# A change to a kernel

A Trainium2 kernel in Tile. Each change is traced through the code before it is run; then its result is given, and at the end why.

## The inputs

From the reference program:

~~~python
D_MODEL = 1024
BATCH = 1
SEQ = 256
DEPTH = 1
CHUNK = 64
N_MEM = 256
EPS = 1e-6
SB_HEADS = 8
SB_HEAD_DIM = 64
SB_WIDTH = SB_HEADS * SB_HEAD_DIM
SB_Q_BLOCK = 128
GDN_HEADS = 4
GDN_HEAD_DIM = 128
GDN_WIDTH = GDN_HEADS * GDN_HEAD_DIM
CONV_WIDTH = 4
X_HEADS = 4
X_HEAD_DIM = D_MODEL // X_HEADS
PEER_HEADS = 8
PEER_KEYS = 128
PEER_EXPERTS = PEER_KEYS * PEER_KEYS
PEER_TOPK = 16
PEER_QDIM = 256
PEER_TOKEN_BLOCK = 128
IN_SPLIT_SIZES = (SB_WIDTH, SB_WIDTH, SB_WIDTH, GDN_WIDTH, GDN_WIDTH, GDN_WIDTH, GDN_WIDTH,
                  GDN_HEADS, GDN_HEADS, D_MODEL, D_MODEL)
IN_COLS = 3 * SB_WIDTH + 4 * GDN_WIDTH + 2 * GDN_HEADS + 2 * D_MODEL
GLA_HEADS = 4
GLA_DK = 128
GLA_DV = 128
GLA_LOWRANK = 16
GLA_TAU = 16.0
GLA_QK = GLA_HEADS * GLA_DK
GLA_V = GLA_HEADS * GLA_DV
SGU_GROUPS = 4
SGU_GROUP_DIM = 128
SGU_BLOCK = 128
SGU_W = SGU_GROUPS * SGU_GROUP_DIM
PEER_DKEY = 256
PEER_NKEYS = 128
PEER_EXPERTS_2 = PEER_NKEYS * PEER_NKEYS
def setup_inputs(seed=0):
    out = dict(first_inputs(seed))
    for name, value in second_inputs(seed + 1).items():
        if name != "x":
            out[name + "_2"] = value
    return out
def setup_inputs(seed=0):
    import zlib
    import numpy as np
    out = dict(_drawn_inputs(seed))
    spreads = {}
    factors = {'g_cross': 3.327,
     'g_mem': 2.79,
     'gla_norm_g_2': 67.424,
     'sgu_ln_g_2': 154.462,
     'sgu_ln_b_2': 156.218,
     'sgu_b_2': 74.261,
     'g_peer': 3.065,
     'norm2_g_2': 21.175}
    for name, (base, spread) in spreads.items():
        noise = np.random.default_rng([zlib.crc32(name.encode()), seed]).standard_normal(out[name].shape)
        drawn = base * np.exp(spread * noise) if base else spread * noise
        out[name] = __import__('jax').numpy.asarray(drawn.astype(out[name].dtype))
    for name, factor in factors.items():
        out[name] = (out[name] * factor).astype(out[name].dtype)
    return out
~~~

## The kernel

This version passes the check below. Parts that the changes do not touch are left out, as marked.

~~~python
from itertools import islice
import numpy as np
import concourse.bass as bass
from concourse import mybir
F32 = mybir.dt.float32
F32R = mybir.dt.float32r
BF16 = mybir.dt.bfloat16
I32 = mybir.dt.int32
U32 = mybir.dt.uint32
AF = mybir.ActivationFunctionType
ALU = mybir.AluOpType
AX = mybir.AxisListType
PSUM = bass.MemoryType.PSUM
DRAM = bass.MemoryType.DRAM
T = 256
D = 1024
EPS = 1e-6
NEG = -3.0e38
SM = {}
CT = {}
MIX = set()
RUNS = [(0, 1, 16), (1, 1, 8), (2, 1, 5), (3, 1, 4), (4, 1, 3), (5, 3, 2), (8, 8, 1)]
NC = 50
ORDER = (4, 5, 6, 7, 0, 1, 2, 3, 8, 9, 10, 11)
def _cols(w):
    k, c = w.shape
    return np.ascontiguousarray(w.reshape(k // 128, 128, c // 128, 128).transpose(2, 1, 0, 3))
def _rows(w):
    k, c = w.shape
    return np.ascontiguousarray(w.reshape(k // 256, 2, 128, c).transpose(0, 2, 1, 3))
def _vec(v):
    return np.ascontiguousarray(v.reshape(-1, 128).T)
def _rep(v):
    return np.ascontiguousarray(np.broadcast_to(v.reshape(1, -1), (128, v.size)))
def _consts():
    i = np.arange(128)
# ... lines 37 to 40 left out
    for _, na, nb in RUNS:
        for _ in range(na):
            starts.append(n)
            n += nb
    out = [
        ("ident", p == f),
        ("ones", np.ones((128, 128))),
        ("rev", same & (p > f)),
        ("iota", np.broadcast_to(f, (128, 128))),
        ("runs", np.broadcast_to(np.array(starts)[None, :], (128, 16))),
        ("pick", np.broadcast_to(np.arange(143)[None, :] == 15, (128, 143))),
        ("chunk", (np.arange(142)[None, :] - 14 == p // 64)),
    ]
# ... lines 54 to 62 left out
    for group in (out, mix):
        n = 0
        for name, a in group:
            CT[name] = (n, a.shape[1])
            n += a.shape[1]
        res.append(np.ascontiguousarray(np.concatenate([np.asarray(a, np.float32) for _, a in group], 1)))
    MIX.update(name for name, _ in mix)
    return res
def prepare(inp):
    a = {k: np.asarray(v) for k, v in inp.items()}
    s = {k: (v[0] if k not in ("x", "mem", "g_final", "final_g_2") else v) for k, v in a.items()}
    tr = lambda x: np.ascontiguousarray(x[0].reshape(T, 8, 128).transpose(2, 1, 0))
    o = dict(zip(("const", "masks"), _consts()))
# ... lines 76 to 132 left out
    def __init__(self, tiles):
        self.tiles = tiles
    def __getitem__(self, k):
        return self.tiles[k // 4][:, k % 4, :]
class Blocks:
    def __init__(self, half):
        self.half = half
    def __getitem__(self, k):
        return self.half[k // 4][:, k % 4 * 128:k % 4 * 128 + 128]
def some(*gens):
    for g in gens:
        yield from g
def drain(g):
    for _ in g:
        pass
def weave(a, b):
    for _ in a:
        yield _
        v = next(b, None)
        if v is not None:
            yield v
    yield from b
def mix(a, b):
    credit = 0.0
    while True:
        if credit <= 0:
            v = next(b, None)
            if v is None:
                yield from a
                return
        else:
            v = next(a, None)
            if v is None:
                yield from b
# ... lines 167 to 169 left out
class Norm:
    def __init__(self, make):
        self.make = make
    def __getattr__(self, name):
        if name not in ("rc", "rb"):
            raise AttributeError(name)
        make, self.make = self.make, None
        make(self)
        return self.__dict__[name]
class Net:
    SPARE = 1.8, 1.2, 1.2
    CONV = 0.8
    AHEAD = 45
    UP = 1.4
    GATES = 0.5, 0.2
    def __init__(self, tc, I, out, taps=None):
        self.tc, self.nc, self.I, self.out, self.taps = tc, tc.nc, I, out, taps
        self.fns, self.loaded = [], None
        self.early = []
    def tap(self, name, ap):
        if self.taps and name in self.taps:
            self.nc.sync.dma_start(self.taps[name], ap)
    def tapv(self, name, v):
        if self.taps and name in self.taps:
            for i, t in enumerate(v.tiles):
                self.nc.sync.dma_start(self.taps[name][:, 4 * i:4 * i + 4, :], t)
    def c(self, name, n=None):
        o, w = CT[name]
        if name in MIX:
            return self.masks[o // 1024][:, o % 1024:o % 1024 + w]
        return self.const[:, o:o + (n or w)]
    def s(self, name):
        o, w = SM[name]
        return self.small[:, o:o + w]
    def big(self, name, shape=(1024,), dt=F32):
        return self.pbig.tile([128] + list(shape), dt, tag="big", name=name)
    def bigs(self, name, n, dt=F32):
        return Vec([self.big(f"{name}{i}", (4, 256), dt) for i in range(n // 4)])
    def mm(self, name="mm"):
        return self.pps.tile([128, 512], F32, tag="mm", bufs=4, name=name)
    def ac(self, name="ac"):
        return self.pps.tile([128, 512], F32, tag="ac", bufs=4, name=name)
    def sm(self, name, n, dt=F32, bufs=1):
        return self.psm.tile([128, n], dt, tag=name, bufs=bufs, name=name)
    def split(self, hi, lo, src):
        self.nc.scalar.activation(hi, src, AF.Copy)
        self.nc.vector.tensor_tensor(lo, src, hi.bitcast(F32), ALU.subtract)
    def load(self, ap):
        raw = self.pw.tile([128, 1024], F32, tag="raw", bufs=RAW, name="raw")
        self.nc.sync.dma_start(raw, ap)
        return raw
    def weight(self, ap):
        raw = self.early.pop() if self.early else self.load(ap)
        wh, wl = [], []
        for i in range(2):
            wh.append(self.pw.tile([128, 512], F32R, tag="wh", bufs=HALF, name="wh"))
            wl.append(self.pw.tile([128, 512], F32R, tag="wl", bufs=HALF, name="wl"))
            self.split(wh[i], wl[i], raw[:, 512 * i:512 * i + 512])
        return Blocks(wh), Blocks(wl)
    def mm3(self, out, pairs):
        n = 3 * len(pairs)
        i = 0
        for ah, al, bh, bl in pairs:
            for l, r in ((ah, bh), (ah, bl), (al, bh)):
                self.nc.tensor.matmul(out, l, r, start=i == 0, stop=i == n - 1)
                i += 1
    def dense(self, w, n, act, use, cost=0.3):
        xh, xl = act
        for ct in range(n):
            wh, wl = self.weight(w[ct].rearrange("p k c -> p (k c)"))
            if ct % 2 == 0:
                ps = self.mm()
            o = ps[:, (ct % 2) * 256:(ct % 2) * 256 + 256]
            self.mm3(o, [(wh[k], wl[k], xh[k], xl[k]) for k in range(8)])
            if ct % 2 == 1 or ct == n - 1:
                use(ct // 2, ps if ct % 2 == 1 else ps[:, :256])
            yield -self.spare
    def dense_half(self, w, n, act, use):
        xh, xl = act
        for cp in range(n):
            wh, wl = self.weight(w[cp].rearrange("p a k c -> p (a k c)"))
            ps = self.mm()
            for a in range(2):
                self.mm3(ps[:, a * 256:a * 256 + 256],
                         [(wh[4 * a + k], wl[4 * a + k], xh[k], xl[k]) for k in range(4)])
            use(cp, ps)
            yield -self.spare
# ... lines 257 to 259 left out
        ps = [self.mm(), self.mm()]
# ... lines 261 to 274 left out
        nc, ts, tt = self.nc, self.nc.vector.tensor_scalar, self.nc.vector.tensor_tensor
# ... lines 276 to 287 left out
    def spread(self, cols, n, out=None):
        nc = self.nc
        dg = self.big("dg", (8, 128))
        nc.vector.tensor_tensor(dg[:, 0:n, :], self.c("ident").unsqueeze(1).broadcast_to([128, n, 128]),
                                cols.unsqueeze(2).broadcast_to([128, n, 128]), ALU.mult)
        res = []
        for b in range(0, n, 4):
            m = min(4, n - b)
            ps = self.ac("spread")
            nc.tensor.matmul(ps[:, 0:m * 128], self.c("ones"), dg[:, b:b + m, :], start=True, stop=True)
            res.append(ps)
        return res
    def begin(self, x, g, name, stats=True):
        def make(N):
            y = N.work[:, 512:768]
            self.nc.vector.tensor_tensor(y, N.sq[:, 0:256], N.sq[:, 256:512], ALU.add)
            ss = self.ac("ss")
            for th in range(2):
                self.colsum(ss, th, 2, y[:, 128 * th:128 * th + 128])
            v = self.sm("nv", 2)
            self.nc.vector.tensor_scalar(v, ss[:, 0:2], 1.0 / D, EPS, ALU.mult, ALU.add)
            N.rc = self.sm("rc", 2, bufs=3)
            self.rsqrt(N.rc, v, name)
            self.rows(N, name)
        N = Norm(make)
        N.x, N.g, N.sq, N.stats, N.name = x, g, None, stats, name
        N.work = self.big(f"{name}w") if stats else None
        N.act = Vec([]), Vec([])
        for i in range(2):
            N.act[0].tiles.append(self.big(f"{name}h{i}", (4, 256), F32R))
            N.act[1].tiles.append(self.big(f"{name}l{i}", (4, 256), F32R))
        return N
    def feed(self, N, cp):
        self.feed_halves(N, cp)
        if N.stats:
            self.feed_squares(N, cp)
    def feed_halves(self, N, cp):
        nc, x = self.nc, N.x
        for k in (2 * cp, 2 * cp + 1):
            h, l, gk = N.act[0][k], N.act[1][k], N.g[:, k:k + 1]
            if k % 2 == 0 or N.name == "xn":
                nc.scalar.activation(h, x[k], AF.Copy, scale=gk)
            else:
                nc.vector.tensor_scalar(h, x[k], gk, None, ALU.mult)
            nc.vector.scalar_tensor_tensor(l, x[k], gk, h.bitcast(F32), ALU.mult, ALU.subtract)
    def feed_squares(self, N, cp):
        nc = self.nc
        if N.sq is None:
            N.sq = N.work[:, 0:512]
        sq = N.work[:, 512:1024] if cp else N.sq
        nc.scalar.activation(sq.rearrange("p (a t) -> p a t", a=2), N.x.pair(2 * cp), AF.Square)
        if cp:
            nc.vector.tensor_tensor(N.sq, N.sq, sq, ALU.add)
    def norm(self, x, g, name, stats=True):
        N = self.begin(x, g, name, stats)
        for cp in range(4):
            self.feed(N, cp)
        return N
    def colsum(self, ps, c, n, x):
        o, w = CT["pick"]
        self.nc.tensor.matmul(ps[:, 0:128], x, self.const[:, o + 15 - c:o + 143 - c], start=c == 0, stop=c == n - 1)
    def rows(self, N, name):
        N.rb = self.sm("rb", 256, bufs=3)
        self.nc.scalar.activation(N.rb, self.spread(N.rc, 2)[0][:, 0:256], AF.Copy)
    def copies(self, v, N, scale=1.0):
        def use(cp, ps):
            dst = v.tiles[cp // 2][:, 2 * (cp % 2):2 * (cp % 2) + 2, :]
            self.scaled(dst, ps, N, scale)
        return use
    def scaled(self, dst, ps, N, scale=1.0, n=2):
        src = ps.rearrange("p (a t) -> p a t", a=n)
        rb = N.rb.unsqueeze(1).broadcast_to([128, n, 256])
        if scale == 1.0:
            self.nc.vector.tensor_tensor(dst, src, rb, ALU.mult)
        else:
            self.nc.vector.scalar_tensor_tensor(dst, src, scale, rb, ALU.mult, ALU.mult)
    def halves(self, name, n):
        return self.bigs(f"{name}h", n, F32R), self.bigs(f"{name}l", n, F32R)
    def act(self, y, name="xn"):
        h, l = [], []
        for i, t in enumerate(y.tiles):
            h.append(self.big(f"{name}h{i}", (4, 256), F32R))
            l.append(self.big(f"{name}l{i}", (4, 256), F32R))
            for k in range(0, 4, 2):
                self.split(h[i][:, k:k + 2, :], l[i][:, k:k + 2, :], t[:, k:k + 2, :])
        return Vec(h), Vec(l)
    def tables(self, which):
        nc = self.nc
        ld = mybir.InstLoadActFuncSet(name=nc.get_next_instruction_name(), act_func_set_id=which,
                                      engine=mybir.EngineType.Activation)
        nc.scalar.add_instruction(ld)
        for i in self.fns:
            self.after(ld, i)
        self.fns, self.loaded = [], ld
    def after(self, x, y):
        self.tc.add_manual_dep(x, y.name, mybir.DependencyInfo(mybir.DependencyClass.NoSync,
                                                               mybir.DependencyReason.DATA), reason="order")
    def fn(self, *args, **kw):
        i = self.nc.scalar.activation(*args, **kw).ins
        if self.loaded is not None:
            self.after(i, self.loaded)
        self.fns.append(i)
    def sb_attention(self, qk, v, o):
        nc = self.nc
        tt = nc.vector.tensor_tensor
        W = 384
# ... lines 394 to 434 left out
    def gdn(self, pads, z, ba, out, ready):
        nc = self.nc
        tt, ts = nc.vector.tensor_tensor, nc.vector.tensor_scalar
# ... lines 438 to 465 left out
        self.fn(w, w, AF.Exp, scale=-1.0)
# ... lines 467 to 475 left out
        ps = self.ac("gc")
# ... lines 477 to 519 left out
        self.fn(dm, dm, AF.Exp, scale=-1.0)
# ... lines 521 to 525 left out
        A = self.big("A", (8, 128))
# ... lines 527 to 540 left out
        vb, kb, kd = (self.big(n, (8, 128)) for n in ("vb", "kb", "kd"))
# ... lines 542 to 546 left out
                nc.tensor.transpose(px[:, j * 128:j * 128 + 128], Tm[:, 4 * b + j, :], self.c("ident"))
            nc.scalar.activation(P[:, 4 * b:4 * b + 4, :], px, AF.Copy)
        yield 2.3
        for s in (2, 4, 8, 16, 32):
            X = self.big("X", (8, 128))
# ... lines 552 to 581 left out
                        nc.tensor.transpose(pk_[:, j * 128:j * 128 + 128], pk(k, 4 * b + j), self.c("ident"))
                        nc.tensor.transpose(pv_[:, j * 128:j * 128 + 128], pk(v, 4 * b + j), self.c("ident"))
# ... lines 584 to 601 left out
        S = self.big("state", (4, 128))
        vn = self.big("vnew", (4, 128))
        for n in range(4):
            th, hf = n // 2, n % 2
            R = slice(64 * hf, 64 * hf + 64)
# ... lines 607 to 635 left out
            if hf == 1:
                rt = rq.rearrange("p (h c) -> p c h", c=2)[:, th, :]
                yield from self.head_out(po, th, z[:, th, :], [self.s("gdn_norm_g")] * 4, out, rt)
    def head_out(self, po, th, z, g, out, rq=None, half=False):
        nc = self.nc
        tt, ts = nc.vector.tensor_tensor, nc.vector.tensor_scalar
# ... lines 642 to 659 left out
        pt = self.ac("hot")
        for h in range(4):
            nc.tensor.transpose(pt[:, h * 128:h * 128 + 128], y[:, h, :], self.c("ident"))
# ... lines 663 to 674 left out
        half = lambda cp: (cp // 2, slice(2 * (cp % 2), 2 * (cp % 2) + 2))
# ... lines 676 to 678 left out
        def use_a(cp, ps):
            i, sl = half(cp)
            d = flat(gates.tiles[i][:, sl, :])
            stt(d, d, 1.0, ps, ALU.add, ALU.mult)
        def use_b(cp, ps):
            i, sl = half(cp)
            d = flat(gates.tiles[2 + i][:, sl, :])
            stt(d, d, 1.0, ps, ALU.add, ALU.mult)
            nc.vector.tensor_tensor(d, d, flat(gates.tiles[i][:, sl, :]), ALU.add)
            hi, lo = flat(m[0].tiles[i][:, sl, :]), flat(m[1].tiles[i][:, sl, :])
            nc.scalar.activation(hi, d, AF.Copy, scale=0.5)
            stt(lo, d, 0.5, hi.bitcast(F32), ALU.mult, ALU.subtract)
# ... lines 691 to 693 left out
    def add_x(self, N):
        def use(cp, ps):
            d = self.x[:, 2 * cp:2 * cp + 2, :].rearrange("p a t -> p (a t)")
            self.nc.vector.tensor_tensor(d, d, ps, ALU.add)
            self.feed(N, cp)
        return use
    def mixer1(self):
# ... lines 701 to 703 left out
        N = self.begin(self.X, self.s("g_mix"), "xn")
        xn = N.act
        for cp in range(4):
# ... lines 707 to 711 left out
        def use_g(cp, ps):
            for a in range(2):
                ct = ORDER[2 * cp + a]
                nc.vector.tensor_tensor(pads[ct // 3][:, ct % 3, 3:259], ps[:, a * 256:a * 256 + 256], N.rb, ALU.mult)
                ready.add(ct)
        ba = self.sm("ba", 16).rearrange("p (c n) -> p c n", c=2)
        ready = set()
        def use_ba(cp, ps):
            y = self.big("bat", (256,))[0:8]
            nc.vector.tensor_tensor(y, ps[0:8, 0:256], N.rb[0:8], ALU.mult)
            pt = self.ac("bat")
            for th in range(2):
                nc.tensor.transpose(pt[:, th * 8:th * 8 + 8], y[:, th * 128:th * 128 + 128], self.c("ident")[0:8, 0:8])
            nc.vector.tensor_copy(ba, pt[:, 0:16].rearrange("p (c n) -> p c n", c=2))
            ready.add("ba")
        def use_z(th, ps):
            self.fn(z[:, th, :], ps, AF.Silu, scale=N.rc[:, th:th + 1])
            if th == 1:
                ready.add("z")
        dg = self.dense([I["w_g"][c] for c in ORDER], 12, xn, use_g)
        next(dg)
        nc.sync.dma_start(self.const, I["const"])
        for cp in range(4):
            self.feed_squares(N, cp)
        for _ in range(3):
            next(dg)
        nc.scalar.dma_start(self.masks[0], I["masks"][:, 0:1024])
        nc.scalar.dma_start(self.masks[1], I["masks"][:, 1024:])
        og, osb = self.halves("og", 4), self.halves("osb", 4)
        gates = self.bigs("gate", 16)
        kv = {}
        def fill():
            for _ in dg:
# ... lines 745 to 751 left out
            yield from self.dense_tok(I["w_v"], xn, lambda th, ps: nc.scalar.activation(
                vs[:, th, :], ps, AF.Copy, scale=N.rc[:, th:th + 1]))
            yield from mix(self.sb_attention(qk, [vs[:, 0, :], vs[:, 1, :]], osb),
                           some(weave(self.dense(I["w_gate"], 16, xn, self.copies(gates, N)), self.memory_norm(kv)),
                                self.memory(kv)))
        drain(mix(self.gdn(pads, z, ba, og, ready), fill()))
        self.tables(EXP_TANH)
        N = self.begin(self.X, self.s("g_cross"), "hn")
        self.branches(gates, I["w_sbu"], osb, I["w_gdu"], og, I["w_mix"], N)
        self.tap("x1", self.x)
        return N, kv
    def memory_norm(self, kv):
        m = self.bigs("mem", 8)
        for i, t in enumerate(m.tiles):
            self.nc.sync.dma_start(t, self.I["memT"][:, 4 * i:4 * i + 4, :])
        N = kv["norm"] = self.begin(Rows(m), self.s("g_mem"), "mn")
        for cp in range(4):
            self.feed_halves(N, cp)
            yield 1.0
            self.feed_squares(N, cp)
            yield 0.6
    def memory(self, kv):
        nc, I, N = self.nc, self.I, kv["norm"]
        kv["k"] = kT = self.bigs("ckT", 8)
        yield from self.dense(I["w_ck"], 8, N.act, self.copies(kT, N))
        kv["v"] = v = [self.big(f"cvv{i}", (2, 512)) for i in range(2)]
        yield from self.memory_values(kv, 0)
    def memory_values(self, kv, c):
        N, v = kv["norm"], kv["v"][c]
        yield from self.dense_tok(self.I["w_cv"][c], N.act, lambda mc, ps: self.nc.scalar.activation(
            v[:, mc, :], ps, AF.Copy, scale=N.rc[:, mc:mc + 1]))
    def patterns(self):
        nc = self.nc
        self.iota4 = self.sm("iota4", 512, BF16).rearrange("p (i t) -> p i t", t=4)
        nc.vector.tensor_copy(self.iota4, self.c("iota").unsqueeze(2).broadcast_to([128, 128, 4]))
        self.iota16, self.runs16 = (self.sm(n, 256, BF16).rearrange("p (a r) -> p a r", a=16)
                                    for n in ("iota16", "runs16"))
        for y, x in ((self.iota16, self.c("iota", 16)), (self.runs16, self.c("runs"))):
            nc.vector.tensor_copy(y, x.unsqueeze(2).broadcast_to([128, 16, 16]))
    def cross(self, N, kv):
        nc, I, kT, v = self.nc, self.I, kv["k"], kv["v"]
        self.patterns()
        q = self.bigs("cxq", 8)
        oo = Vec([self.big(f"coh{i}", (4, 256), F32R) for i in range(2)]), \
            Vec([self.big(f"col{i}", (4, 256), F32R) for i in range(2)])
        pT = {}
        def weights(h):
            ps = self.ac("cs")
            for th in range(2):
                for kk in range(2):
                    nc.tensor.matmul(ps[:, th * 256:th * 256 + 256], q[2 * h + kk][:, th * 128:th * 128 + 128],
                                     kT[2 * h + kk], start=kk == 0, stop=kk == 1)
            st = self.sm("cst", 6, bufs=2)
            nc.vector.tensor_reduce(st[:, 0:2], ps.rearrange("p (c m) -> p c m", c=2), AX.X, ALU.max)
            nc.vector.tensor_scalar(st[:, 0:2], st[:, 0:2], -1.0, None, ALU.mult)
            p = self.big("cp", (2, 256))
            for th in range(2):
                self.fn(p[:, th, :], ps[:, th * 256:th * 256 + 256], AF.Exp, bias=st[:, th:th + 1],
                                     accum_out=st[:, 2 + th:3 + th])
            nc.vector.reciprocal(st[:, 4:6], st[:, 2:4])
            nc.vector.tensor_tensor(p, p, st[:, 4:6].unsqueeze(2).broadcast_to([128, 2, 256]), ALU.mult)
            pt = self.ac("cpt")
            for th in range(2):
                for mc in range(2):
                    nc.tensor.transpose(pt[:, mc * 256 + th * 128:mc * 256 + th * 128 + 128],
                                        p[:, th, mc * 128:mc * 128 + 128], self.c("ident"))
            pT[h] = self.big("pT", (2, 256))
            nc.scalar.activation(pT[h].rearrange("p a t -> p (a t)"), pt, AF.Copy)
        def head(h):
            po = self.ac("cpo")
            for dc in range(2):
                c0 = h * 256 + dc * 128
                for mc in range(2):
                    nc.tensor.matmul(po[:, dc * 256:dc * 256 + 256], v[c0 // 512][:, mc, c0 % 512:c0 % 512 + 128],
                                     pT[h][:, mc, :], start=mc == 0, stop=mc == 1)
            fl = lambda x: x.tiles[h // 2][:, 2 * (h % 2):2 * (h % 2) + 2, :].rearrange("p a t -> p (a t)")
            self.split(fl(oo[0]), fl(oo[1]), po)
        cq = self.copies(q, N, 1.0 / 16)
        def use(cp, ps):
            cq(cp, ps)
            weights(cp)
            if cp < 2:
                head(cp)
        drain(self.dense(I["w_cq"], 8, N.act, use))
        drain(self.memory_values(kv, 1))
        head(2)
        head(3)
        N = self.begin(self.X, self.s("g_peer"), "pn")
        drain(self.dense(I["w_co"], 8, oo, self.add_x(N)))
        self.tap("x2", self.x)
        return N
    def peer(self, N, g, wpq, sub, shared, u, v, gelu, final):
        nc, tc = self.nc, self.tc
        tt, ts = nc.vector.tensor_tensor, nc.vector.tensor_scalar
        self.spare = self.SPARE[1]
        xn = Vec([self.big(f"pxh{i}", (4, 256), F32R) for i in range(2)]), \
            Vec([self.big(f"pxl{i}", (4, 256), F32R) for i in range(2)])
        subs = [self.big(f"sub{i}") for i in range(1 if shared else 2)]
        for i, t in enumerate(subs):
            w = min(1024, sub.shape[1])
            nc.sync.dma_start(t[:, :w], sub[:, 1024 * i:1024 * i + w])
        if shared:
            key = lambda h, p: subs[0][:, p * 128:p * 128 + 128]
        else:
            key = lambda h, p: subs[h // 4][:, (h % 4 * 2 + p) * 128:(h % 4 * 2 + p) * 128 + 128]
        st = {(hq, th): self.big(f"S{hq}{th}", (8, 128)) for hq in range(2) for th in range(2)}
        work = [self.big(f"work{i}") for i in range(2)]
        def use_q(cp, ps):
            h = cp
            qf = self.big("pq", (512,))
            nc.scalar.activation(qf, ps, AF.Copy)
            for th in range(2):
                pz = self.ac("psc")
                for p in range(2):
                    nc.tensor.matmul(pz[:, p * 128:p * 128 + 128], qf[:, p * 256 + th * 128:p * 256 + th * 128 + 128],
                                     key(h, p), start=True, stop=True)
                nc.scalar.activation(st[h // 4, th][:, 2 * (h % 4):2 * (h % 4) + 2, :],
                                     pz[:, 0:256].rearrange("p (a n) -> p a n", a=2), AF.Copy,
                                     scale=N.rc[:, th:th + 1])
        sel2 = self.big("sel", (2, 3, 128))
        sel = [sel2[:, th] for th in range(2)]
        ids = self.sm("ids", 512, BF16).rearrange("p (c t) -> p c t", c=2)
        gate = self.sm("gate", 256)
        iota = self.c("iota")
        def route(hq, th):
            S = st[hq, th]
            tv = self.sm("tv", 128).rearrange("p (h q r) -> p h q r", h=4, q=2)
            ti = self.sm("ti", 128, U32).rearrange("p (h q r) -> p h q r", h=4, q=2)
            for a in range(8):
                h, p = a // 2, a % 2
                scr = self.sm("scr", 128, bufs=2)
                v0, v1 = tv[:, h, p, 0:8], tv[:, h, p, 8:16]
                nc.vector.max(v0, S[:, a, :])
                nc.vector.max_index(ti[:, h, p, 0:8], v0, S[:, a, :])
                nc.vector.match_replace(scr, v0, S[:, a, :], NEG)
                nc.vector.max(v1, scr)
                nc.vector.max_index(ti[:, h, p, 8:16], v1, scr)
                yield 1.1
            tf = self.sm("tf", 128).rearrange("p (h q r) -> p h q r", h=4, q=2)
# ... lines 891 to 893 left out
            for a, na, nb in RUNS:
                d = cand[:, :, off:off + na * nb].rearrange("p h (a b) -> p h a b", a=na)
                x = tv[:, :, 0, a:a + na].unsqueeze(3).broadcast_to([128, 4, na, nb])
                y = tv[:, :, 1, 0:nb].unsqueeze(2).broadcast_to([128, 4, na, nb])
                if na == 1:
                    d, x, y = d[:, :, 0, :], x[:, :, 0, :], y[:, :, 0, :]
# ... lines 900 to 903 left out
            w, dw = (self.sm(n, 64).rearrange("p (h a) -> p h a", h=4) for n in ("rw", "rdw"))
            nc.vector.scalar_tensor_tensor(w, tf[:, :, 0, :], 64.0, self.c("runs").unsqueeze(1).broadcast_to([128, 4, 16]),
                                           ALU.mult, ALU.add)
            nc.vector.tensor_copy(dw[:, :, 0:1], w[:, :, 0:1])
            tt(dw[:, :, 1:16], w[:, :, 1:16], w[:, :, 0:15], ALU.subtract)
            yield 1.4
            bv = self.sm("bv", 64).rearrange("p (h r) -> p h r", h=4)
            bp = self.sm("bp", 64, U32).rearrange("p (h r) -> p h r", h=4)
            for h in range(4):
                scr = self.sm("scr2", NC, bufs=2)
                nc.vector.max(bv[:, h, 0:8], cand[:, h, :])
                nc.vector.max_index(bp[:, h, 0:8], bv[:, h, 0:8], cand[:, h, :])
                nc.vector.match_replace(scr, bv[:, h, 0:8], cand[:, h, :], NEG)
                nc.vector.max(bv[:, h, 8:16], scr)
                nc.vector.max_index(bp[:, h, 8:16], bv[:, h, 8:16], scr)
                yield 0.7
            sl = slice(64 * hq, 64 * hq + 64)
            tt(sel[th][:, 2, sl].rearrange("p (h r) -> p h r", h=4), bv, bv[:, :, 0:1].broadcast_to([128, 4, 16]),
               ALU.subtract)
            bf = self.sm("bf", 64, BF16).rearrange("p (h r) -> p h r", h=4)
            nc.vector.tensor_copy(bf, bp)
            prod = work[0].rearrange("p (h a r) -> p h a r", h=4, a=16)
            half = work[1].bitcast(BF16)
            hot, low = (half[:, 1024 * i:1024 * i + 1024].rearrange("p (h a r) -> p h a r", h=4, a=16)
                        for i in range(2))
            over = lambda x: x.unsqueeze(2).broadcast_to([128, 4, 16, 16])
            each = lambda x: x.unsqueeze(3).broadcast_to([128, 4, 16, 16])
            tt(hot, over(bf), self.runs16.unsqueeze(1).broadcast_to([128, 4, 16, 16]), ALU.is_ge)
            yield 0.8
            tt(prod, hot, each(dw), ALU.mult)
            yield 1.1
            ex = self.sm("ex", 64)
# ... lines 936 to 942 left out
            nc.vector.tensor_copy(sel[th][:, 0, sl], ei[:, 0:64])
            tt(bf, bp, ei[:, 64:128].rearrange("p (h r) -> p h r", h=4), ALU.subtract)
            tt(hot, over(bf), self.iota16.unsqueeze(1).broadcast_to([128, 4, 16, 16]), ALU.is_equal)
            yield 1.0
            tt(low, hot, each(tf[:, :, 1, :]), ALU.mult)
            yield 1.1
            for n in (8, 4, 2):
# ... lines 950 to 952 left out
            if hq == 1:
                gt = sel[th][:, 2, :]
                nc.scalar.activation(gt, gt, AF.Exp)
                gt = gt.rearrange("p (h r) -> p h r", h=8)
                z = self.sm("gz", 8)
                nc.vector.tensor_reduce(z, gt, AX.X, ALU.add)
                nc.vector.reciprocal(z, z)
                tt(gt, gt, z.unsqueeze(2).broadcast_to([128, 8, 16]), ALU.mult)
                pt = self.ac("pid")
                for c in range(3):
                    nc.tensor.transpose(pt[:, c * 128:c * 128 + 128], sel[th][:, c, :], self.c("ident"))
                nc.vector.tensor_copy(ids[:, :, th * 128:th * 128 + 128],
                                      pt[:, 0:256].rearrange("p (c t) -> p c t", c=2))
                nc.vector.tensor_copy(gate[:, th * 128:th * 128 + 128], pt[:, 256:384])
                yield 1.0
        gd = self.pdram.tile([16, 128, 128, 16], F32, tag="gd", name="gd")
        def gates():
            for t0 in range(0, T, 4):
                if t0 % 16 == 0:
                    gs = [st[t0 // 16 % 2, i].rearrange("p a t -> p (a t)").rearrange("p (i t) -> p i t", t=16)
                          for i in range(2)]
                o2 = work[t0 // 4 % 2].rearrange("p (c t i) -> p c t i", c=2, t=4)
                oi, oj = o2[:, 0], o2[:, 1]
                hot = self.sm("hot", 1024, BF16, bufs=2).rearrange("p (c i t) -> p c i t", c=2, t=4)
                tt(hot, self.iota4.unsqueeze(1).broadcast_to([128, 2, 128, 4]),
                   ids[:, :, t0:t0 + 4].unsqueeze(2).broadcast_to([128, 2, 128, 4]), ALU.is_equal)
                nc.scalar.activation(oi, hot[:, 0].rearrange("p i t -> p t i"), AF.Copy)
                yield self.GATES[0]
                tt(oj.rearrange("p t j -> p j t"), hot[:, 1],
                   gate[:, t0:t0 + 4].unsqueeze(1).broadcast_to([128, 128, 4]), ALU.mult)
                pg = self.ac("pg")
                for t in range(4):
                    nc.tensor.matmul(pg[:, t * 128:t * 128 + 128], oj[:, t, :], oi[:, t, :], start=True, stop=True)
                pv = pg.rearrange("p (t i) -> p i t", t=4)
                for i in range(2):
                    nc.scalar.activation(gs[i][:, :, t0 % 16:t0 % 16 + 4], pv[:, 64 * i:64 * i + 64, :], AF.Copy)
                if t0 % 16 == 12:
                    for i in range(2):
                        nc.sync.dma_start(gd[t0 // 16, :, 64 * i:64 * i + 64, :], gs[i])
                yield self.GATES[1]
        hs = {}
        def up():
            for i0 in range(0, 128, 2):
                if i0 % 4 == 0:
                    hs[i0 // 4] = self.big("hid", (4, 256))
                ps = self.mm("ph")
                for a in range(2):
                    wh, wl = self.weight(u[i0 + a].rearrange("p k c -> p (k c)"))
                    self.mm3(ps[:, a * 256:a * 256 + 256],
                             [(wh[k], wl[k], xn[0][k], xn[1][k]) for k in range(8)])
                    if a == 1:
                        self.fn(hs[i0 // 4][:, i0 % 4:i0 % 4 + 2, :].rearrange("p a t -> p (a t)"), ps,
                                             gelu)
                    yield -self.UP
        dq = self.dense(wpq, 16, N.act, use_q)
        def normalized():
            for k in range(8):
                gk = g[:, k:k + 1]
                y = self.sm("pny", 256, bufs=2)
                nc.vector.scalar_tensor_tensor(y, self.X[k], gk, N.rb, ALU.mult, ALU.mult)
                self.split(xn[0][k], xn[1][k], y)
                yield 0.7
        gt = {}
        ops = {}
        def fetch(i0):
            for th in range(2):
                gt[i0, th] = self.big("gt", (8, 8, 16))
                nc.sync.dma_start(gt[i0, th], gd[8 * th:8 * th + 8, :, i0:i0 + 8, :].rearrange("g j i t -> j g i t"))
        def prep(i0):
            h = hs[i0 // 4]
            if i0 % 8 == 4 and i0 + 4 < 128:
                fetch(i0 + 4)
            for th in range(2):
                hv = h[:, :, 128 * th:128 * th + 128].rearrange("p i (g t) -> p i g t", g=8)
                gv = gt[i0 // 8 * 8, th][:, :, i0 % 8:i0 % 8 + 4, :].rearrange("p g i t -> p i g t")
                tt(hv, hv, gv, ALU.mult)
                yield
            ah, al = ops[i0] = self.big("dah", (4, 256), F32R), self.big("dal", (4, 256), F32R)
            for i in range(0, 4, 2):
                self.split(ah[:, i:i + 2, :], al[:, i:i + 2, :], h[:, i:i + 2, :])
                yield
        def chain():
            yield from normalized()
            yield from route(0, 0)
            yield from route(0, 1)
            yield from dq
            yield from route(1, 0)
            yield from route(1, 1)
            yield from gates()
            fetch(0)
            for _ in prep(0):
                yield 0.6
        for _ in range(8):
            next(dq)
        ug = up()
        drain(mix(chain(), some(dq, islice(ug, self.AHEAD * 2))))
        acc = [[self.ac("acc") for _ in range(2)] for _ in range(2)]
        gf = None
        def tokens():
            nc.sync.dma_start(gf, final)
            for th in range(2):
                for k in range(8):
                    nc.tensor.matmul(acc[th][k // 4][:, k % 4 * 128:k % 4 * 128 + 128],
                                     self.X[k][:, 128 * th:128 * th + 128], self.c("ident"), start=False, stop=False)
                    if k % 4 == 3:
                        yield
        xg = tokens()
        for i0 in range(0, 128, 4):
            pn = prep(i0 + 4) if i0 < 124 else iter(())
            ah, al = ops[i0]
            for i in range(4):
                wh, wl = self.weight(v[i0 + i])
                e = i0 + i
                for q in range(4):
                    th, dh = (q // 2, q % 2) if e == 127 else (q % 2, q // 2)
                    sl = slice(th * 128, th * 128 + 128)
                    for j, (l, r) in enumerate(((ah, wh), (ah, wl), (al, wh))):
                        nc.tensor.matmul(acc[th][dh], l[:, i, sl], r.half[dh],
                                         start=e == 0 and j == 0, stop=e == 127 and j == 2)
                next(ug, None)
                next(pn, None)
                if i0 >= 64:
                    if gf is None:
                        gf = self.big("gfin")
                    next(xg, None)
            drain(pn)
        return acc, gf
    def between(self, acc, gf):
        nc = self.nc
        tt, ts = nc.vector.tensor_tensor, nc.vector.tensor_scalar
        gg = self.sm("gg", 8)
        tt(gg, self.s("g_final"), self.s("norm1_g_2"), ALU.mult)
        xt = []
        for th in range(2):
            xt.append(self.big(f"xt{th}"))
            for dh in range(2):
                sl = slice(512 * dh, 512 * dh + 512)
                if dh:
                    nc.scalar.activation(xt[th][:, sl], acc[th][dh], AF.Copy)
                else:
                    nc.vector.tensor_copy(xt[th][:, sl], acc[th][dh])
        for cp in range(4):
            pt = self.mm("pot")
            for a in range(2):
                for th in range(2):
                    c = cp * 2 + a
                    nc.tensor.transpose(pt[:, a * 256 + th * 128:a * 256 + th * 128 + 128],
                                        xt[th][:, c * 128:c * 128 + 128], self.c("ident"))
            d = self.x[:, 2 * cp:2 * cp + 2, :].rearrange("p a t -> p (a t)")
            if cp % 2:
                nc.vector.tensor_copy(d, pt)
            else:
                nc.scalar.activation(d, pt, AF.Copy)
        N = self.norm(self.X, gg, "xn", stats=False)
        v, r = self.sm("bv4", 4), self.sm("br4", 4)
        for th in range(2):
# ... lines 1109 to 1119 left out
        R = Norm(None)
        R.rc = r1
        self.rows(R, "b1")
        def later(first):
            for k in range(8):
                i = nc.vector.scalar_tensor_tensor(self.X[k], self.X[k], self.s("g_final")[:, k:k + 1], R.rb,
                                                   ALU.mult, ALU.mult)
                self.after(i.ins, first)
        N.later = later
        return N
    def finish(self, acc, gf):
        nc = self.nc
        tt, ts = nc.vector.tensor_tensor, nc.vector.tensor_scalar
        for th in range(2):
            v, r = self.sm("fv", 3, bufs=2), self.sm("fr", 1, bufs=2)
            o = self.big("fino")
            for dh in range(2):
                sl = slice(512 * dh, 512 * dh + 512)
                y = self.big("bty", (512,))
                nc.scalar.activation(y, acc[th][dh], AF.Square, accum_out=v[:, dh:dh + 1])
# ... lines 1140 to 1150 left out
    def mixer2(self, N):
        nc, I = self.nc, self.I
        tt = nc.vector.tensor_tensor
# ... lines 1154 to 1179 left out
        G = AF.Gelu_apprx_tanh
# ... lines 1181 to 1206 left out
        def gla():
            tt(ks, ks, e, ALU.mult)
            yield 1.1
            S = None
            for n in range(4):
                th, hf = n // 2, n % 2
                R = slice(64 * hf, 64 * hf + 64)
# ... lines 1214 to 1225 left out
                S = Sn
# ... lines 1227 to 1262 left out
        def fill():
            rc = self.sm("rch", 2)
            nc.vector.tensor_scalar(rc, N.rc, 0.5, None, ALU.mult)
            def use_r(th, ps):
                self.fn(rh[:, th, :], ps, AF.Tanh, scale=rc[:, th:th + 1])
                nc.scalar.activation(rt[:, th, :], ps, AF.Copy, scale=N.rc[:, th:th + 1])
                nc.vector.scalar_tensor_tensor(rt[:, th, :], rh[:, th, :], 1.0, rt[:, th, :], ALU.add, ALU.mult)
                if th == 1:
                    ready.append("r")
            yield from self.dense_tok(I["w2_r"], n1, use_r)
            yield 1.2
# ... lines 1274 to 1278 left out
            yield from mix(sgu(), self.dense(I["w2_gate"], 16, n1, self.copies(gates, N)))
        drain(mix(gla(), fill()))
        self.loaded = None
        self.tapv("yb", yb)
        self.tap("x3", self.x)
        N = self.begin(self.X, self.s("norm2_g_2"), "pn")
# ... lines 1285 to 1287 left out
    def run(self, upto=99):
        tc, nc, I = self.tc, self.nc, self.I
        from contextlib import ExitStack
        with ExitStack() as es:
            keep = es.enter_context(tc.tile_pool(name="keep", bufs=1))
            self.pw = es.enter_context(tc.tile_pool(name="w", bufs=2))
            self.psm = es.enter_context(tc.tile_pool(name="sm", bufs=1))
            self.pbig = es.enter_context(tc.tile_pool(name="big", bufs=NBIG))
            self.pps = es.enter_context(tc.tile_pool(name="ps", bufs=4, space=PSUM))
            self.pdram = es.enter_context(tc.tile_pool(name="dr", bufs=2, space=DRAM))
            self.x = keep.tile([128, 8, 256], F32, name="x")
            self.small = keep.tile([128, I["small"].shape[1]], F32, name="small")
            self.const = keep.tile([128, I["const"].shape[1]], F32, name="const")
            for b in range(2):
                nc.sync.dma_start(self.x[:, 4 * b:4 * b + 4, :], I["xT"][:, 4 * b:4 * b + 4, :])
                if b == 0:
                    nc.scalar.dma_start(self.small, I["small"])
                    self.early = [self.load(I["w_g"][ORDER[0]].rearrange("p k c -> p (k c)"))]
            self.X = Rows(self.x)
            self.masks = [self.big("masks0"), self.big("masks1", (640,))]
            N, kv = self.mixer1()
            if upto < 2:
                return
            N = self.cross(N, kv)
            if upto < 3:
                return
            final = [I["gfin"][i:i + 1, :].broadcast_to([128, 1024]) for i in range(2)]
            N = self.between(*self.peer(N, self.s("g_peer"), I["w_pq"], I["sub1"], False, I["u1"], I["v1"], AF.Gelu,
                                        final[0]))
            if upto < 4:
                return
            N = self.mixer2(N)
            if upto < 5:
                return
            self.finish(*self.peer(N, self.s("norm2_g_2"), I["w2_pq"], I["sub2"], True, I["u2"], I["v2"],
                                   AF.Gelu_apprx_tanh, final[1]))
class Rows:
    def __init__(self, x):
        self.x = x
    def __getitem__(self, k):
        return self.x[k] if isinstance(self.x, Vec) else self.x[:, k, :]
    def pair(self, k):
        return self.x.tiles[k // 4][:, k % 4:k % 4 + 2, :] if isinstance(self.x, Vec) else self.x[:, k:k + 2, :]
NBIG = 32
RAW, HALF = 4, 8
EXP_TANH, EXP_LN, GELU_TANH, SILU = 0, 6, 11, 18
def kernel(**inputs):
    import concourse.bacc as bacc
    import concourse.tile as tile
    from concourse.bass_utils import run_bass_kernel_spmd
    arrays = prepare(inputs)
    nc = bacc.Bacc("TRN2", target_bir_lowering=False, num_devices=1)
    I = {n: nc.dram_tensor(f"in_{n}_dram", a.shape, mybir.dt.from_np(a.dtype), kind="ExternalInput").ap()
         for n, a in arrays.items()}
    out = nc.dram_tensor("out_0_dram", (T, D), F32, kind="ExternalOutput").ap()
    with tile.TileContext(nc) as tc:
        Net(tc, I, out).run()
    r = run_bass_kernel_spmd(nc, [{f"in_{n}_dram": a for n, a in arrays.items()}], core_ids=[0])
    return np.asarray(r.results[0]["out_0_dram"]).reshape(1, T, D)
~~~

## The check

Each version is built for the chip and then run in the instruction-level simulator with its race detector on. The run must end, and the outputs must be finite and agree with the reference within bounds. A version can fail by a data race, a semaphore race, a deadlock, NaN or inf, wrong values, a read of memory that it has not written, or a refusal by the build. The simulator fills memory that was never written with NaN and refuses most reads of bytes that still belong to an earlier tile. Tile gives a tile its slot at its first write; tiles of one tag take their slots in the order in which the code first writes them, while other ready work may be reordered; a deadlock over slots is found when the kernel is built.

## Change 1, to the kernel above

~~~diff
--- before.py
+++ after.py
@@ -5,6 +5,7 @@
 F32 = mybir.dt.float32
 F32R = mybir.dt.float32r
 BF16 = mybir.dt.bfloat16
+F16 = mybir.dt.float16
 I32 = mybir.dt.int32
 U32 = mybir.dt.uint32
 AF = mybir.ActivationFunctionType
@@ -179,9 +180,9 @@
 class Net:
     SPARE = 1.8, 1.2, 1.2
     CONV = 0.8
-    AHEAD = 45
+    AHEAD = 47
     UP = 1.4
-    GATES = 0.5, 0.2
+    GATES = 0.5, 0.3
     def __init__(self, tc, I, out, taps=None):
         self.tc, self.nc, self.I, self.out, self.taps = tc, tc.nc, I, out, taps
         self.fns, self.loaded = [], None
@@ -782,7 +783,7 @@
             v[:, mc, :], ps, AF.Copy, scale=N.rc[:, mc:mc + 1]))
     def patterns(self):
         nc = self.nc
-        self.iota4 = self.sm("iota4", 512, BF16).rearrange("p (i t) -> p i t", t=4)
+        self.iota4 = self.sm("iota4", 512, F16).rearrange("p (i t) -> p i t", t=4)
         nc.vector.tensor_copy(self.iota4, self.c("iota").unsqueeze(2).broadcast_to([128, 128, 4]))
         self.iota16, self.runs16 = (self.sm(n, 256, BF16).rearrange("p (a r) -> p a r", a=16)
                                     for n in ("iota16", "runs16"))
@@ -794,7 +795,7 @@
         q = self.bigs("cxq", 8)
         oo = Vec([self.big(f"coh{i}", (4, 256), F32R) for i in range(2)]), \
             Vec([self.big(f"col{i}", (4, 256), F32R) for i in range(2)])
-        pT = {}
+        pT, probs = {}, {}
         def weights(h):
             ps = self.ac("cs")
             for th in range(2):
@@ -804,17 +805,18 @@
             st = self.sm("cst", 6, bufs=2)
             nc.vector.tensor_reduce(st[:, 0:2], ps.rearrange("p (c m) -> p c m", c=2), AX.X, ALU.max)
             nc.vector.tensor_scalar(st[:, 0:2], st[:, 0:2], -1.0, None, ALU.mult)
-            p = self.big("cp", (2, 256))
+            p = probs[h] = self.big("cp", (2, 256))
             for th in range(2):
                 self.fn(p[:, th, :], ps[:, th * 256:th * 256 + 256], AF.Exp, bias=st[:, th:th + 1],
                                      accum_out=st[:, 2 + th:3 + th])
             nc.vector.reciprocal(st[:, 4:6], st[:, 2:4])
             nc.vector.tensor_tensor(p, p, st[:, 4:6].unsqueeze(2).broadcast_to([128, 2, 256]), ALU.mult)
+        def turn(h):
             pt = self.ac("cpt")
             for th in range(2):
                 for mc in range(2):
                     nc.tensor.transpose(pt[:, mc * 256 + th * 128:mc * 256 + th * 128 + 128],
-                                        p[:, th, mc * 128:mc * 128 + 128], self.c("ident"))
+                                        probs[h][:, th, mc * 128:mc * 128 + 128], self.c("ident"))
             pT[h] = self.big("pT", (2, 256))
             nc.scalar.activation(pT[h].rearrange("p a t -> p (a t)"), pt, AF.Copy)
         def head(h):
@@ -829,11 +831,16 @@
         cq = self.copies(q, N, 1.0 / 16)
         def use(cp, ps):
             cq(cp, ps)
+            if cp:
+                turn(cp - 1)
             weights(cp)
-            if cp < 2:
-                head(cp)
+            if 0 < cp < 3:
+                head(cp - 1)
         drain(self.dense(I["w_cq"], 8, N.act, use))
-        drain(self.memory_values(kv, 1))
+        mv = self.memory_values(kv, 1)
+        next(mv)
+        turn(3)
+        drain(mv)
         head(2)
         head(3)
         N = self.begin(self.X, self.s("g_peer"), "pn")
@@ -856,10 +863,16 @@
             key = lambda h, p: subs[h // 4][:, (h % 4 * 2 + p) * 128:(h % 4 * 2 + p) * 128 + 128]
         st = {(hq, th): self.big(f"S{hq}{th}", (8, 128)) for hq in range(2) for th in range(2)}
         work = [self.big(f"work{i}") for i in range(2)]
-        def use_q(cp, ps):
-            h = cp
+        last = []
+        def use_q(h, ps):
             qf = self.big("pq", (512,))
             nc.scalar.activation(qf, ps, AF.Copy)
+            scores()
+            last.append((h, qf))
+        def scores():
+            if not last:
+                return
+            h, qf = last.pop()
             for th in range(2):
                 pz = self.ac("psc")
                 for p in range(2):
@@ -870,8 +883,8 @@
                                      scale=N.rc[:, th:th + 1])
         sel2 = self.big("sel", (2, 3, 128))
         sel = [sel2[:, th] for th in range(2)]
-        ids = self.sm("ids", 512, BF16).rearrange("p (c t) -> p c t", c=2)
-        gate = self.sm("gate", 256)
+        ids = self.sm("ids", 512, F16).rearrange("p (c t) -> p c t", c=2)
+        gate = self.sm("gate", 512, F16).rearrange("p (c t) -> p c t", c=2)
         iota = self.c("iota")
         def route(hq, th):
             S = st[hq, th]
@@ -963,7 +976,11 @@
                     nc.tensor.transpose(pt[:, c * 128:c * 128 + 128], sel[th][:, c, :], self.c("ident"))
                 nc.vector.tensor_copy(ids[:, :, th * 128:th * 128 + 128],
                                       pt[:, 0:256].rearrange("p (c t) -> p c t", c=2))
-                nc.vector.tensor_copy(gate[:, th * 128:th * 128 + 128], pt[:, 256:384])
+                rest = self.sm("scr", 128, bufs=2)
+                nc.scalar.activation(rest, pt[:, 256:384], AF.Copy, scale=GATE)
+                part = [gate[:, c, th * 128:th * 128 + 128] for c in range(2)]
+                nc.vector.tensor_copy(part[0], rest)
+                tt(part[1], rest, part[0], ALU.subtract)
                 yield 1.0
         gd = self.pdram.tile([16, 128, 128, 16], F32, tag="gd", name="gd")
         def gates():
@@ -971,21 +988,21 @@
                 if t0 % 16 == 0:
                     gs = [st[t0 // 16 % 2, i].rearrange("p a t -> p (a t)").rearrange("p (i t) -> p i t", t=16)
                           for i in range(2)]
-                o2 = work[t0 // 4 % 2].rearrange("p (c t i) -> p c t i", c=2, t=4)
-                oi, oj = o2[:, 0], o2[:, 1]
-                hot = self.sm("hot", 1024, BF16, bufs=2).rearrange("p (c i t) -> p c i t", c=2, t=4)
-                tt(hot, self.iota4.unsqueeze(1).broadcast_to([128, 2, 128, 4]),
+                hot = work[t0 // 4 % 2].bitcast(F16).rearrange("p (c i t) -> p c i t", c=4, t=4)
+                tt(hot[:, 0:2], self.iota4.unsqueeze(1).broadcast_to([128, 2, 128, 4]),
                    ids[:, :, t0:t0 + 4].unsqueeze(2).broadcast_to([128, 2, 128, 4]), ALU.is_equal)
-                nc.scalar.activation(oi, hot[:, 0].rearrange("p i t -> p t i"), AF.Copy)
                 yield self.GATES[0]
-                tt(oj.rearrange("p t j -> p j t"), hot[:, 1],
-                   gate[:, t0:t0 + 4].unsqueeze(1).broadcast_to([128, 128, 4]), ALU.mult)
+                tt(hot[:, 2:4], hot[:, 1:2].broadcast_to([128, 2, 128, 4]),
+                   gate[:, :, t0:t0 + 4].unsqueeze(2).broadcast_to([128, 2, 128, 4]), ALU.mult)
                 pg = self.ac("pg")
                 for t in range(4):
-                    nc.tensor.matmul(pg[:, t * 128:t * 128 + 128], oj[:, t, :], oi[:, t, :], start=True, stop=True)
+                    for c in (2, 3):
+                        nc.tensor.matmul(pg[:, t * 128:t * 128 + 128], hot[:, c, :, t], hot[:, 0, :, t],
+                                         start=c == 2, stop=c == 3)
                 pv = pg.rearrange("p (t i) -> p i t", t=4)
                 for i in range(2):
-                    nc.scalar.activation(gs[i][:, :, t0 % 16:t0 % 16 + 4], pv[:, 64 * i:64 * i + 64, :], AF.Copy)
+                    nc.scalar.activation(gs[i][:, :, t0 % 16:t0 % 16 + 4], pv[:, 64 * i:64 * i + 64, :], AF.Copy,
+                                         scale=1 / GATE)
                 if t0 % 16 == 12:
                     for i in range(2):
                         nc.sync.dma_start(gd[t0 // 16, :, 64 * i:64 * i + 64, :], gs[i])
@@ -1033,9 +1050,11 @@
                 yield
         def chain():
             yield from normalized()
+            scores()
             yield from route(0, 0)
             yield from route(0, 1)
             yield from dq
+            scores()
             yield from route(1, 0)
             yield from route(1, 1)
             yield from gates()
@@ -1060,15 +1079,20 @@
         for i0 in range(0, 128, 4):
             pn = prep(i0 + 4) if i0 < 124 else iter(())
             ah, al = ops[i0]
+            w = {}
             for i in range(4):
-                wh, wl = self.weight(v[i0 + i])
-                e = i0 + i
-                for q in range(4):
-                    th, dh = (q // 2, q % 2) if e == 127 else (q % 2, q // 2)
+                w[i] = self.weight(v[i0 + i])
+                todo = [(i, q % 2, q // 2) for q in range(4)]
+                if i0 + i == 126:
+                    todo = []
+                elif i0 + i == 127:
+                    todo = [(2 + q % 2, q // 4, q // 2 % 2) for q in range(8)]
+                for n, th, dh in todo:
+                    wh, wl = w[n]
                     sl = slice(th * 128, th * 128 + 128)
                     for j, (l, r) in enumerate(((ah, wh), (ah, wl), (al, wh))):
-                        nc.tensor.matmul(acc[th][dh], l[:, i, sl], r.half[dh],
-                                         start=e == 0 and j == 0, stop=e == 127 and j == 2)
+                        nc.tensor.matmul(acc[th][dh], l[:, n, sl], r.half[dh], start=i0 + n == 0 and j == 0,
+                                         stop=i0 + n == 127 and j == 2)
                 next(ug, None)
                 next(pn, None)
                 if i0 >= 64:
@@ -1328,8 +1352,9 @@
         return self.x[k] if isinstance(self.x, Vec) else self.x[:, k, :]
     def pair(self, k):
         return self.x.tiles[k // 4][:, k % 4:k % 4 + 2, :] if isinstance(self.x, Vec) else self.x[:, k:k + 2, :]
-NBIG = 32
-RAW, HALF = 4, 8
+NBIG = 33
+RAW, HALF = 4, 7
+GATE = 32768.0
 EXP_TANH, EXP_LN, GELU_TANH, SILU = 0, 6, 11, 18
 def kernel(**inputs):
     import concourse.bacc as bacc
~~~

### Trace

1. Hunks in order.
 - `F16` is added. `AHEAD` goes 45 to 47 and `GATES` 0.2 to 0.3 (emission pacing).
 - `iota4` becomes F16 (sm tag, same 1024 bytes).
 - `cross`: `weights` is split into `weights` and `turn`; tiles `cp` and `pT` (tag big) and `cpt` (tag ac) move; `next(mv)` is added.
 - `use_q`/`scores`: tile `pq` lives until the next head; `psc` (ac) and `st` writes come later.
 - `ids` and `gate` become F16; `rest` is added on tag `scr`.
 - `gates()`: `hot` moves from sm into `work`; fp16 matmuls go into `pg`; scales are added.
 - `chain`: two `scores()` calls.
 - Final loop: experts 126 and 127 are regrouped.
 - `NBIG` 33, `HALF` 7, `GATE` 32768.

2. `cross` by hand. cp=0: `cq`, `weights(0)`, no turn or head. cp=1: `turn(0)`, `weights(1)`, `head(0)`. cp=2: `turn(1)`, `weights(2)`, `head(1)`. cp=3: `turn(2)`, `weights(3)`; `0 < cp < 3` is false. Afterwards come `turn(3)`, `head(2)`, `head(3)`. Does every head find its `pT`? `pT[h] = self.big("pT", (2, 256))` is set and filled in `turn(h)`, which always precedes `head(h)`. Each `turn(h)` reads `probs[h]`, fully normalized in `weights(h)`. Heads 2 and 3 read `v[1]`, written by `mv`, which is drained before them.

3. `next(mv)` needs at least one yield. `memory_values` delegates to `dense_tok`, whose body is partly left out; the printed uses show it only as a yielding source. If it yields at least once, `turn(3)` lands between two weight steps. `turn` takes an `ac` bank while `dense_tok` holds `mm` banks, so no bank is shared. Live big tiles in `cross`, counted generously: q 2, oo 4, kT 2, v 2, hn 4, mn 4, masks 2, cp 2, pT 4, which is 26 of 33; `cp` held one head longer fits.

4. `use_q` and `scores`. `dense(wpq, 16, ...)` calls `use_q` on odd ct. Eight `next(dq)` give heads 0 to 3: `use_q(0)` finds `last` empty and appends; `use_q(1)` scores 0; `use_q(3)` scores 2 and leaves head 3 in `last`. Can `route(0, 0)` read `st[0, 0]` before head 3 is written? If `mix` runs `dq` first, `use_q(4)` scores head 3. Otherwise the `scores()` after `normalized()` pops head 3. Either way heads 0 to 3 precede `route(0, 0)` in the code.
 Head 7: `yield from dq` finishes or finds `dq` spent, then `scores()` pops whatever remains, before `route(1, 0)`. A head popped by the first `scores()` is not scored again, since `last.pop()` removes it, and `last` never holds two because `use_q` pops before appending.

5. Does holding `pq` for head 7 form a slot cycle with early `hid` tiles? Until that call live are st 4, work 2, sel 1, px 4, subs at most 2, pq 1, which is 14, leaving 19 for `hid`. Should `hid` fill them, its gelu waits while `scores` needs only `psc` from `ac`, and `route` as printed takes sm tiles. The release of `pq` does not depend on a later big tile.

6. `N.rc` is now made lazily inside `scores` at `use_q(1)`, with `pz` already taken: pz, ss and spread are three `ac` banks of four. Its inputs `N.sq` and `N.work` were completed by `feed`. This closes.

7. Dtypes and shapes in `gates()`. `work[...].bitcast(F16)` is 1024 fp32 = 2048 halves = 4·128·4. `ids[:, :, t0:t0 + 4].unsqueeze(2)` gives [128,2,1,4], broadcast to [128,2,128,4]; with the partition dim that is three free dims. `hot[:, 1:2].broadcast_to(...)` reads block 1 while the output is blocks 2 and 3, so nothing overlaps. Iota and ids lie in 0 to 127, exact in fp16, so `is_equal` holds. The Trainium skill's VectorE page says compute is fp32 internally, so the fp16 and fp32 inputs of `tt(part[1], rest, part[0], ALU.subtract)` convert on load.

8. Does fp16 lose the gate or overflow? `gt` is a softmax weight, at most 1, so `rest` is at most 32768, under 65504. `part[0]` carries 11 bits and `part[1]` the remainder, so relative error for sizeable gates is near 2^-22; tiny gates lose at most about 2^-25/32768 in absolute terms. `scale=1 / GATE` is an exact power of two. No infinity arises.

9. The matmuls: `hot[:, c, :, t]` is [128,128] with step 4, lhsT = gate·onehot_j, rhs = onehot_i, so the output is [j, i] as before and `pv` is unchanged. Per t: c=2 with start, c=3 with stop. t=0 uses columns 0 to 127, t=3 columns 384 to 511, one bank. Could the start of t=1 destroy the sum of t=0? The Trainium skill's PSUM page says the first matmul clears bits over the bank, not data, and that PSUM writes land in issue order. Each pair closes before the next start as written, so only already finished sums lose their bits.

10. Buffer reuse: `hot` at t0=0 sits in work[0], t0=4 in work[1], t0=8 in work[0] again; it is rewritten after the matmuls that read it, a dependency on a tile that Tile tracks. `route` left both works before `gates()` in code order. The first read of each block: 0 and 1 are written by `is_equal`, 2 and 3 by the multiply. `gate` and `ids` are filled in both halves by th=0 and th=1 in `route(1, *)`. `rest` shares tag `scr` with the same shape, two slots, last read by the subtraction just after.

11. Slots of `big` late in `peer`. Before: 90 up steps, i0 to 88, 23 `hid`. Now 94 steps, i0 to 92, 24 `hid`, and `NBIG` grows by one. At `prep(0)`: px 4, hid 24, gt 2, dah and dal 2 = 32 of 33. In trip i0=0, `fetch(8)`: px 4, hid 23, gt 2, ops 2, plus 2 new = 33, exactly full. Then dah(4) and dal(4) need two: gt(0) is released by the second multiply of `prep(4)`, which precedes the splits. Later hid24 takes the slot of hid1 or of ops(0), neither of which depends on hid24. A middle trip, i0=8: hid 3 to 25 is 23, px 4, gt 2, ops 2, gt 2 = 33 again. During `gates()`, `hid` past its slots waits for st and work, which `gates()` frees without needing a big tile. No cycle.

12. `HALF` 7. One `weight` takes two wh and two wl. In the last group i=2 runs nothing, then `todo` at i=3 is (2,0,0),(3,0,0),(2,0,1),(3,0,1),(2,1,0),(3,1,0),(2,1,1),(3,1,1). So w[2] and w[3] are live: 4 of 7. `ug` needs only 34 more steps and was exhausted long before. Stop falls on n=3, j=2 of each accumulator; start on expert 0 for each. Every product appears once. `dense`, `dense_half` and `up` use one weight at a time; `dense_tok` is partly hidden.

13. Space per partition: big +4096, wh and wl −2048 each, sm `hot` −4096; `gate`, `ids`, `iota4` unchanged. The total shrinks by 4096 bytes. `GATE` is a module global defined before `kernel` runs, and the local `w` in `peer` is not captured by `route`, which assigns its own.

14. Weighing: no fault was found. The riskiest new access is the exactly full 33-slot state around `fetch(8)`; it is closed by gt(0)'s last read, `tt(hv, hv, gv, ALU.mult)`, which precedes the first write of dah(4). The residual risk is the hidden `dense_tok` with seven halves. The forecast is that the version passes.

Verdict before the run: it passes the check (chance of passing: 87 in 100).

### Result

The version passed the check.

## Why change 1 passed

A near version was refused by the build:

~~~text
ValueError: Not enough space for pool "big" with 128 kb per partition, max_allocated=0 in MemoryType.SB. There was 127.625 kb per partition left
  Pool allocated at kernel.py:1301
  line 1350, in kernel: Net(tc, I, out).run()
  line 1297, in run: with ExitStack() as es:
~~~

From that version to this one (the hunks that bear on the fault; 11 others are left out):

~~~diff
--- before.py
+++ after.py
@@ -871,6 +884,6 @@
         sel2 = self.big("sel", (2, 3, 128))
         sel = [sel2[:, th] for th in range(2)]
-        ids = self.sm("ids", 512, BF16).rearrange("p (c t) -> p c t", c=2)
-        gate = self.sm("gate", 768, BF16).rearrange("p (c t) -> p c t", c=3)
+        ids = self.sm("ids", 512, F16).rearrange("p (c t) -> p c t", c=2)
+        gate = self.sm("gate", 512, F16).rearrange("p (c t) -> p c t", c=2)
         iota = self.c("iota")
         def route(hq, th):
@@ -978,19 +989,19 @@
                     gs = [st[t0 // 16 % 2, i].rearrange("p a t -> p (a t)").rearrange("p (i t) -> p i t", t=16)
                           for i in range(2)]
-                hot = self.sm("hot", 1024, BF16, bufs=2).rearrange("p (c i t) -> p c i t", c=2, t=4)
-                tt(hot, self.iota4.unsqueeze(1).broadcast_to([128, 2, 128, 4]),
+                hot = work[t0 // 4 % 2].bitcast(F16).rearrange("p (c i t) -> p c i t", c=4, t=4)
+                tt(hot[:, 0:2], self.iota4.unsqueeze(1).broadcast_to([128, 2, 128, 4]),
                    ids[:, :, t0:t0 + 4].unsqueeze(2).broadcast_to([128, 2, 128, 4]), ALU.is_equal)
                 yield self.GATES[0]
-                oj = work[t0 // 4 % 2].bitcast(BF16)[:, 0:1536].rearrange("p (c j t) -> p c j t", c=3, t=4)
-                for c in range(3):
-                    tt(oj[:, c], hot[:, 1], gate[:, c, t0:t0 + 4].unsqueeze(1).broadcast_to([128, 128, 4]), ALU.mult)
+                tt(hot[:, 2:4], hot[:, 1:2].broadcast_to([128, 2, 128, 4]),
+                   gate[:, :, t0:t0 + 4].unsqueeze(2).broadcast_to([128, 2, 128, 4]), ALU.mult)
                 pg = self.ac("pg")
                 for t in range(4):
-                    for c in range(3):
-                        nc.tensor.matmul(pg[:, t * 128:t * 128 + 128], oj[:, c, :, t], hot[:, 0, :, t],
-                                         start=c == 0, stop=c == 2)
+                    for c in (2, 3):
+                        nc.tensor.matmul(pg[:, t * 128:t * 128 + 128], hot[:, c, :, t], hot[:, 0, :, t],
+                                         start=c == 2, stop=c == 3)
                 pv = pg.rearrange("p (t i) -> p i t", t=4)
                 for i in range(2):
-                    nc.scalar.activation(gs[i][:, :, t0 % 16:t0 % 16 + 4], pv[:, 64 * i:64 * i + 64, :], AF.Copy)
+                    nc.scalar.activation(gs[i][:, :, t0 % 16:t0 % 16 + 4], pv[:, 64 * i:64 * i + 64, :], AF.Copy,
+                                         scale=1 / GATE)
                 if t0 % 16 == 12:
                     for i in range(2):
@@ -1335,6 +1353,7 @@
     def pair(self, k):
         return self.x.tiles[k // 4][:, k % 4:k % 4 + 2, :] if isinstance(self.x, Vec) else self.x[:, k:k + 2, :]
-NBIG = 32
-RAW, HALF = 4, 8
+NBIG = 33
+RAW, HALF = 4, 7
+GATE = 32768.0
 EXP_TANH, EXP_LN, GELU_TANH, SILU = 0, 6, 11, 18
 def kernel(**inputs):
~~~

The place that could most easily have broken is SBUF space, because the change raises `NBIG` to 33. Each big slot is 4096 bytes.

The near version asked for 32 slots, 128 KiB, with 127.625 KiB left, so it was 384 bytes short. The message names the "big" pool, whose space is what the other pools leave.

In that version `gate = self.sm("gate", 768, BF16)` took 1536 bytes, while `hot = self.sm("hot", 1024, BF16, bufs=2)` still took 4096. The earlier passing kernel had the same `hot` but a 1024-byte gate. It therefore kept 128.125 KiB, enough by 128 bytes.

This version sets the gate to 512 F16 values (512 bytes back). It moves `hot` into `work[t0 // 4 % 2].bitcast(F16)` (4096 back), and `HALF` 7 frees one `wh` and one `wl` slot of 2048 each (4096 back). That leaves 127.625 + 8.5 = 136.125 KiB against 132 KiB for 33 slots, a margin of 4.125 KiB.

The rule comes from the message: the pool must fit in what remains. The two-part gate stays accurate through `scale=GATE` and its exact inverse.

The trace in hindsight. Step 13 decided it: its net saving of 4096 bytes, added to the old kernel's 128-byte margin, gives the 4.125 KiB recounted here.

Step 5 holds on the printed code. `some(dq, islice(ug, self.AHEAD * 2))` starts `up` only once `dq` is spent, so in code order the first `hid` comes after the last matmul on the four `N.act` tiles, and only the `pq` of head 7 can still be held; 14 live tiles leave 19 for `hid`. Its conclusion stands, since the release of `pq` needs no later big tile.

The recount of step 11 agrees: 4 + 23 + 2 + 2 + 2 = 33.

Steps 3 and 12 rested partly on the left-out `dense_tok`. The pass settles that `next(mv)` yields, that seven halves suffice and that the full 33 slots do not deadlock; chip behaviour is not run.

To carry over. When a change adds pool slots or widens a small tile, add up in bytes what every other tag gains or gives back; here 512 bytes of gate decided whether the big pool fitted.
